# Early band scaling for the pool mixer: first-half norm factor moved to the Pool engine, weight-piece order shifted around the layer-0 gate

A Trainium2 kernel in raw Bass, reviewed for correctness before it was run.

## The reference

~~~python
import jax, jax.numpy as jnp
from jax import lax
import numpy as np
D_MODEL = 1024
BATCH = 1
SEQ = 256
DEPTH = 2
GRID_W = 64
N_HEADS = 8
KV_HEADS = 2
HEAD_DIM = 64
Q_PER_KV = N_HEADS // KV_HEADS
AXIS_DIM = HEAD_DIM // 2
ROPE_THETA = 10000.0
Q_BLOCK = 128
Q_DIM = N_HEADS * HEAD_DIM
KV_DIM = KV_HEADS * HEAD_DIM
CONV_CH = D_MODEL // 2
CONV_WIDTH = 31
IN_PROJ_DIM = Q_DIM + 2 * KV_DIM + 2 * CONV_CH
MIX_DIM = Q_DIM + CONV_CH
POOL_WINDOWS = (2, 4, 8, 16)
POOL_GROUPS = len(POOL_WINDOWS)
POOL_GC = D_MODEL // POOL_GROUPS
FFN_DIM = 2816
N_EXPERTS = 8
TOP_K = 2
EXPERT_DIM = 3584
PLE_DIM = 256
EPS = 1e-6
kernel_name = "hybrid_attn_conv_pool_moe_encoder"
def rms_norm(x, g):
    xf = x.astype(jnp.float32)
    y = xf * lax.rsqrt(jnp.mean(xf * xf, axis=-1, keepdims=True) + EPS)
    return (y * g.astype(jnp.float32)).astype(x.dtype)
def layer_norm(x, g, b):
    xf = x.astype(jnp.float32)
    mu = jnp.mean(xf, axis=-1, keepdims=True)
    var = jnp.mean(jnp.square(xf - mu), axis=-1, keepdims=True)
    y = (xf - mu) * lax.rsqrt(var + EPS)
    return (y * g.astype(jnp.float32) + b.astype(jnp.float32)).astype(x.dtype)
def axial_rope_tables(seq):
    rows = seq // GRID_W
    r = jnp.broadcast_to(jnp.arange(rows, dtype=jnp.float32)[:, None], (rows, GRID_W)).reshape(seq)
    c = jnp.broadcast_to(jnp.arange(GRID_W, dtype=jnp.float32)[None, :], (rows, GRID_W)).reshape(seq)
    inv = ROPE_THETA ** (-jnp.arange(0, AXIS_DIM, 2, dtype=jnp.float32) / AXIS_DIM)
    ang = jnp.concatenate([r[:, None] * inv, c[:, None] * inv], axis=-1)
    return jnp.cos(ang)[None, :, None, :], jnp.sin(ang)[None, :, None, :]
def apply_rope(x, cos, sin):
    xf = x.astype(jnp.float32)
    half = HEAD_DIM // 2
    x1, x2 = xf[..., :half], xf[..., half:]
    return jnp.concatenate([x1 * cos - x2 * sin, x2 * cos + x1 * sin], axis=-1).astype(x.dtype)
def block_attention(q, k, v):
    b, s = q.shape[0], q.shape[1]
    nb = s // Q_BLOCK
    qb = q.reshape(b, nb, Q_BLOCK, KV_HEADS, Q_PER_KV, HEAD_DIM).transpose(1, 0, 2, 3, 4, 5)
    scale = HEAD_DIM ** -0.5
    def one_block(q_blk):
        sc = jnp.einsum('bqhgd,bkhd->bhgqk', q_blk, k).astype(jnp.float32) * scale
        pr = jax.nn.softmax(sc, axis=-1).astype(v.dtype)
        return jnp.einsum('bhgqk,bkhd->bqhgd', pr, v)
    out = lax.map(one_block, qb)
    return out.transpose(1, 0, 2, 3, 4, 5).reshape(b, s, Q_DIM)
def attn_conv_mixer(hn, w_in, q_g, k_g, conv_w, conv_b, cln_g, cln_b, w_out, cos, sin):
    b, s, _ = hn.shape
    proj = jnp.einsum('bsd,de->bse', hn, w_in)
    q = proj[..., :Q_DIM].reshape(b, s, N_HEADS, HEAD_DIM)
    k = proj[..., Q_DIM:Q_DIM + KV_DIM].reshape(b, s, KV_HEADS, HEAD_DIM)
    v = proj[..., Q_DIM + KV_DIM:Q_DIM + 2 * KV_DIM].reshape(b, s, KV_HEADS, HEAD_DIM)
    u = proj[..., Q_DIM + 2 * KV_DIM:]
    q = apply_rope(rms_norm(q, q_g), cos, sin)
    k = apply_rope(rms_norm(k, k_g), cos, sin)
    a_out = block_attention(q, k, v)
    u = u[..., :CONV_CH] * jax.nn.sigmoid(u[..., CONV_CH:])
    u = lax.conv_general_dilated(
        u, conv_w[:, None, :], window_strides=(1,),
        padding=[(CONV_WIDTH // 2, CONV_WIDTH // 2)],
        dimension_numbers=('NWC', 'WIO', 'NWC'),
        feature_group_count=CONV_CH) + conv_b
    c_out = jax.nn.silu(layer_norm(u, cln_g, cln_b))
    mix = jnp.concatenate([a_out, c_out], axis=-1)
    return jnp.einsum('bse,ed->bsd', mix, w_out)
def multiscale_pool_mixer(hn, pool_w, pool_scale):
    b, s, d = hn.shape
    hf = hn.astype(jnp.float32)
    cs = jnp.concatenate([jnp.zeros((b, 1, d), jnp.float32), jnp.cumsum(hf, axis=1)], axis=1)
    t = jnp.arange(s)
    outs = []
    for g, w in enumerate(POOL_WINDOWS):
        left = w // 2
        right = w - 1 - left
        lo = jnp.clip(t - left, 0, s - 1)
        hi = jnp.clip(t + right, 0, s - 1)
        seg = cs[..., g * POOL_GC:(g + 1) * POOL_GC]
        win_sum = seg[:, hi + 1] - seg[:, lo]
        cnt = (hi - lo + 1).astype(jnp.float32)[None, :, None]
        outs.append(win_sum / cnt - hf[..., g * POOL_GC:(g + 1) * POOL_GC])
    y = jnp.stack(outs, axis=2).astype(hn.dtype)
    y = jnp.einsum('bsgc,gcd->bsgd', y, pool_w).reshape(b, s, d)
    return y * pool_scale
def swiglu(h, wg, wu, wd):
    return jnp.einsum('bsf,fd->bsd', jax.nn.silu(jnp.einsum('bsd,df->bsf', h, wg)) * jnp.einsum('bsd,df->bsf', h, wu), wd)
def moe_swiglu(h, router_w, wg, wu, wd):
    logits = jnp.einsum('bsd,de->bse', h, router_w).astype(jnp.float32)
    top_v, top_i = lax.top_k(logits, TOP_K)
    top_p = jax.nn.softmax(top_v, axis=-1)
    gates = jnp.einsum('bske,bsk->bse', jax.nn.one_hot(top_i, N_EXPERTS, dtype=jnp.float32), top_p).astype(h.dtype)
    out = jnp.zeros_like(h)
    for e in range(N_EXPERTS):
        out = out + gates[..., e:e + 1] * swiglu(h, wg[e], wu[e], wd[e])
    return out
def setup_inputs(seed: int = 0) -> dict:
    key = jax.random.key(seed)
    ks = iter(jax.random.split(key, 40))
    n_even = (DEPTH + 1) // 2
    n_odd = DEPTH // 2
    f32 = jnp.float32
    def nrm(shape, scale):
        return jax.random.normal(next(ks), shape, f32) * scale
    def gain(shape):
        return 1.0 + 0.05 * jax.random.normal(next(ks), shape, f32)
    return {
        "x": nrm((BATCH, SEQ, D_MODEL), 1.0),
        "p": nrm((DEPTH, BATCH, SEQ, PLE_DIM), 1.0),
        "norm_mix": gain((DEPTH, D_MODEL)),
        "norm_ffn": gain((DEPTH, D_MODEL)),
        "w_in": nrm((n_even, D_MODEL, IN_PROJ_DIM), D_MODEL ** -0.5),
        "q_norm": gain((n_even, HEAD_DIM)),
        "k_norm": gain((n_even, HEAD_DIM)),
        "conv_w": nrm((n_even, CONV_WIDTH, CONV_CH), CONV_WIDTH ** -0.5),
        "conv_b": nrm((n_even, CONV_CH), 0.02),
        "conv_ln_g": gain((n_even, CONV_CH)),
        "conv_ln_b": nrm((n_even, CONV_CH), 0.02),
        "w_out": nrm((n_even, MIX_DIM, D_MODEL), MIX_DIM ** -0.5),
        "ffn_wg": nrm((n_even, D_MODEL, FFN_DIM), D_MODEL ** -0.5),
        "ffn_wu": nrm((n_even, D_MODEL, FFN_DIM), D_MODEL ** -0.5),
        "ffn_wd": nrm((n_even, FFN_DIM, D_MODEL), FFN_DIM ** -0.5),
        "pool_w": nrm((n_odd, POOL_GROUPS, POOL_GC, POOL_GC), POOL_GC ** -0.5),
        "pool_scale": gain((n_odd, D_MODEL)),
        "router_w": nrm((n_odd, D_MODEL, N_EXPERTS), D_MODEL ** -0.5),
        "moe_wg": nrm((n_odd, N_EXPERTS, D_MODEL, EXPERT_DIM), D_MODEL ** -0.5),
        "moe_wu": nrm((n_odd, N_EXPERTS, D_MODEL, EXPERT_DIM), D_MODEL ** -0.5),
        "moe_wd": nrm((n_odd, N_EXPERTS, EXPERT_DIM, D_MODEL), EXPERT_DIM ** -0.5),
        "ple_norm": gain((DEPTH, D_MODEL)),
        "ple_gate_w": nrm((DEPTH, D_MODEL, D_MODEL), D_MODEL ** -0.5),
        "ple_proj": nrm((DEPTH, PLE_DIM, D_MODEL), PLE_DIM ** -0.5),
    }
def reference(x, p, norm_mix, norm_ffn, w_in, q_norm, k_norm, conv_w, conv_b,
              conv_ln_g, conv_ln_b, w_out, ffn_wg, ffn_wu, ffn_wd, pool_w,
              pool_scale, router_w, moe_wg, moe_wu, moe_wd, ple_norm,
              ple_gate_w, ple_proj):
    cos, sin = axial_rope_tables(x.shape[1])
    h = x
    for i in range(DEPTH):
        j = i // 2
        hn = rms_norm(h, norm_mix[i])
        if i % 2 == 0:
            h = h + attn_conv_mixer(hn, w_in[j], q_norm[j], k_norm[j], conv_w[j], conv_b[j],
                                    conv_ln_g[j], conv_ln_b[j], w_out[j], cos, sin)
            h = h + swiglu(rms_norm(h, norm_ffn[i]), ffn_wg[j], ffn_wu[j], ffn_wd[j])
        else:
            h = h + multiscale_pool_mixer(hn, pool_w[j], pool_scale[j])
            h = h + moe_swiglu(rms_norm(h, norm_ffn[i]), router_w[j], moe_wg[j], moe_wu[j], moe_wd[j])
        gate = jax.nn.sigmoid(jnp.einsum('bsd,de->bse', rms_norm(h, ple_norm[i]), ple_gate_w[i]))
        h = h + gate * jnp.einsum('bsk,kd->bsd', p[i], ple_proj[i])
    return h
_drawn_inputs = setup_inputs
def setup_inputs(seed=0):
    import zlib
    import numpy as np
    out = dict(_drawn_inputs(seed))
    spreads = {}
    factors = {'q_norm': 5.538, 'k_norm': 8.0, 'conv_b': 2.82, 'conv_ln_b': 3.522, 'ple_norm': 2.721}
    for name, (base, spread) in spreads.items():
        noise = np.random.default_rng([zlib.crc32(name.encode()), seed]).standard_normal(out[name].shape)
        drawn = base * np.exp(spread * noise) if base else spread * noise
        out[name] = __import__('jax').numpy.asarray(drawn.astype(out[name].dtype))
    for name, factor in factors.items():
        out[name] = (out[name] * factor).astype(out[name].dtype)
    return out
~~~

## The kernel before

This version passed the check below.

Parts that the change does not touch are left out, as marked.

~~~python
import concourse.bass as bass
import numpy as np
from concourse import mybir
F32 = mybir.dt.float32
F32R = mybir.dt.float32r
I32 = mybir.dt.int32
U32 = mybir.dt.uint32
ALU = mybir.AluOpType
ACT = mybir.ActivationFunctionType
AX = mybir.AxisListType
P = 128
D = 1024
SEQ = 256
T = SEQ // P
KT = D // P
GRID_W = 64
HEADS, KV_HEADS, HEAD_DIM = 8, 2, 64
HALF = HEAD_DIM // 2
QK = (HEADS + KV_HEADS) * HEAD_DIM
CONV_CH, CONV_W = 512, 31
CT = CONV_CH // P
PAD = CONV_W // 2
POOL_WINDOWS = (2, 4, 8, 16)
FFN = 2816
NE, EF = 8, 3584
PLE = 256
EPS = 1e-6
COLS = 512
ROWS = 4
PIECE = 1024
CHUNK = 4 * PIECE
RING = 7
AHEAD = 4
FREE_AFTER = 4
NOWHERE = -1000.0
REACH = max(POOL_WINDOWS) // 2
BAND = P + REACH
C_IDENT, C_IOTA, C_MEAN, C_ONES, C_BEFORE, C_COS, C_SIN, C_TOKEN, C_ROW, C_END = 0, 128, 256, 384, 512, 640, 704, 768, 770, 778
V_GAINS, V_CONV_W = 0, 6 * KT
V_CONV_B = V_CONV_W + CT * CONV_W
V_LN_G, V_LN_B, V_ROUTER = V_CONV_B + CT, V_CONV_B + 2 * CT, V_CONV_B + 3 * CT
V_END = V_ROUTER + KT * NE
# ... lines 43 to 64 left out
DENSE = dense_chunks()
EXPERT = expert_chunks()
RAW = (1, 2, 4, 5)
SCALED = (0, 3)
SHARED = 13
PE_TAPS = tuple((3, k) for k in range(CONV_W)) + tuple((2, k) for k in range(SHARED, CONV_W))
EARLY_TAPS = tuple((c, k) for k in range(13) for c in range(2))
LATE_TAPS = tuple((c, k) for k in range(13, CONV_W) for c in range(2))
LATE_TAPS = tuple(x for n, t in enumerate(LATE_TAPS) for x in ((t,) if n % 2 or n // 2 >= SHARED else (t, (2, n // 2))))
EARLY_DIAGS = 9
ND, NX = len(DENSE), len(EXPERT)
GROUPS = EF // COLS
XP = 4 * NX
MAIN = NE - 1
ITERS = MAIN + NE
COLUMNS = 2 * NE + 1
BLOCKS = ITERS + 1
FIRST = [sum(c[3] for c in DENSE[:n]) for n in range(ND + 1)]
PB = FIRST[ND]
# ... lines 84 to 93 left out
XSLOT = [slot_of(ND + i) for i in range(NX)]
XFILL = [sum(dmas_of(m) for m in range(1, ND) if slot_of(m) == XSLOT[i]) + 1 + sum(XSLOT[q] == XSLOT[i] for q in range(i))
         for i in range(NX)]
PER = NX // RING
LAST = [(name, j, 4) for name, j in EXPERT] + [("proj1", 0, 2), ("gate1", 0, 4), ("gate1", 1, 4)]
NL = len(LAST)
LPIECE = [sum(c[2] for c in LAST[:i]) for i in range(NL + 1)]
LSLOT = [XSLOT[i % NX] for i in range(NL)]
LFILL = [sum(LSLOT[q] == LSLOT[i] for q in range(1, i + 1)) for i in range(NL)]
def last_chunk(q):
    return max(i for i in range(NL) if LPIECE[i] <= q)
def kernel_program(nc, a, out):
    def sb(name, shape, dt=F32):
        return nc.alloc_sbuf_tensor(name, shape, dt)
    def sem(name):
        return nc.alloc_semaphore(name)
# ... lines 110 to 118 left out
    misc = sb("misc", [P, 2048])
    spread = sb("spread", [P, SEQ], F32R)
    tok_of = sb("tok_of", [P, 1], U32)
    row_of = sb("row_of", [P, T, 2], U32)
    cst = sb("cst", [P, C_END])
    vec = sb("vec", [P, V_END])
    gains = vec[:, V_GAINS:V_CONV_W].rearrange("p (i k) -> p i k", k=KT)
    conv_w = vec[:, V_CONV_W:V_CONV_B].rearrange("p (c w) -> p c w", c=CT)
    conv_b, ln_g, ln_b = vec[:, V_CONV_B:V_LN_G], vec[:, V_LN_G:V_LN_B], vec[:, V_LN_B:V_ROUTER]
    rw = vec[:, V_ROUTER:V_END].rearrange("p (k e) -> p k e", k=KT)
    ss = sb("ss", [P, 6, T])
    std = sb("std", [P, 6, T])
    rstd = sb("rstd", [P, 6, T])
    ss_half = sb("ss_half", [P, T, 2])
    half_bias = sb("half_bias", [P, T])
    eps = sb("eps", [P, 1])
    unused = sb("unused", [P, 2])
    s_small = sb("s_small", [P, 64])
    qk_scale = sb("qk_scale", [P, 2 * 20])
    rw_hi = sb("rw_hi", [P, KT, NE], F32R)
    rw_lo = sb("rw_lo", [P, KT, NE], F32R)
    rt = sb("rt", [P, 160])
    idx8 = sb("idx8", [P, T, 8], U32)
    slot_tab = sb("slot_tab", [P, T, COLUMNS])
    most = sb("most", [P, 1], I32)
    slot_tab_late = sb("slot_tab_late", [P, T * NE])
    ident = cst[:, C_IDENT:C_IOTA]
    iota = cst[:, C_IOTA:C_MEAN]
    mean_mat = cst[:, C_MEAN:C_ONES]
    ones_mat = cst[:, C_ONES:C_BEFORE]
    before_mat = cst[:, C_BEFORE:C_COS]
# ... lines 150 to 202 left out
    x_rows = nc.dram_tensor("x_rows", (SEQ, D), F32, kind="Internal").ap()
    y_rows = nc.dram_tensor("y_rows", (BLOCKS * P, D), F32, kind="Internal").ap()
    Y = nc.alloc_psum_tensor("Y", [P, 4, 512], F32)
    G = nc.alloc_psum_tensor("G", [P, 4, 512], F32)
# ... lines 207 to 223 left out
    tr_done, nhi_done, nlo_done = sem("tr_done"), sem("nhi_done"), sem("nlo_done")
    qkv_copied, qk_ss, qk_std, qk_rot = sem("qkv_copied"), sem("qk_ss"), sem("qk_std"), sem("qk_rot")
    qk_tr, qk_tr_copied = sem("qk_tr"), sem("qk_tr_copied")
    sig_done, glu_done, pads_set = sem("sig_done"), sem("glu_done"), sem("pads_set")
    conv_v = [sem(f"conv_v{c}") for c in range(3)]
    diag_a, conv_mm, conv_out = sem("diag_a"), sem("conv_mm"), sem("conv_out")
    table_set, q_sq, k_sq, k_zero = sem("table_set"), sem("q_sq"), sem("k_sq"), sem("k_zero")
    sc_done, neg_done, exp_done, nrm_done = sem("sc_done"), sem("neg_done"), sem("exp_done"), sem("nrm_done")
    pt_done, pt_copied, o_done, o_hi, o_lo = sem("pt_done"), sem("pt_copied"), sem("o_done"), sem("o_hi"), sem("o_lo")
    mean_mm, cent_done, sq_done, var_mm = sem("mean_mm"), sem("cent_done"), sem("sq_done"), sem("var_mm")
    lnstd_done, lnn_done, silu_c, c_hi, c_lo = sem("lnstd_done"), sem("lnn_done"), sem("silu_c"), sem("c_hi"), sem("c_lo")
    factor_d, factor_mm, factor_out, fscaled = sem("factor_d"), sem("factor_mm"), sem("factor_out"), sem("fscaled")
    fsilu, fmul, fhi, flo = sem("fsilu"), sem("fmul"), sem("fhi"), sem("flo")
    ptok_tr, p_hi, p_lo, sig_gate, gated = sem("ptok_tr"), sem("p_hi"), sem("p_lo"), sem("sig_gate"), sem("gated")
    gate_add, half_sq, bias_set, band_scaled = sem("gate_add"), sem("half_sq"), sem("bias_set"), sem("band_scaled")
    pool_scaled, pooled = sem("pool_scaled"), sem("pooled")
    bank_done = sem("bank_done")
    rw_hi_done, rw_lo_done, logit_mm, route_v, gap_exp = sem("rw_hi_done"), sem("rw_lo_done"), sem("logit_mm"), sem("route_v"), sem("gap_exp")
    logit_out, logit_tr = sem("logit_out"), sem("logit_tr")
    mask_done, rank_mm, tabs_done = sem("mask_done"), sem("rank_mm"), sem("tabs_done")
    pick_done = sem("pick_done")
    row_step = sem("row_step")
    gath_mm, xhi_done, xlo_done = sem("gath_mm"), sem("xhi_done"), sem("xlo_done")
    xsilu, xmul = sem("xsilu"), sem("xmul")
    at_mm, at_hi, at_lo = sem("at_mm"), sem("at_hi"), sem("at_lo")
    gain_in, x_rows_in, y_rows_in = sem("gain_in"), sem("x_rows_in"), sem("y_rows_in")
    row_scaled, x_scaled = sem("row_scaled"), sem("x_scaled")
    tok_mm, tok_out, x_row_in = sem("tok_mm"), sem("tok_out"), sem("x_row_in")
    y_out, rows_made, pair_add = sem("y_out"), sem("rows_made"), sem("pair_add")
    y_zero = sem("y_zero")
    pair_in = [sem(f"pair_in{t}") for t in range(T)]
# ... lines 255 to 286 left out
    def _(sp):
# ... lines 288 to 290 left out
        for t in range(T):
            sp.dma_start(h[:, t, :], a["x"][0, t * P:(t + 1) * P, :]).then_inc(x_in[t], 16)
        def load_ab(n, first, last, done):
            dst = ring[:, slot_of(n), :].rearrange("p (k h n) -> p k h n", k=KT, h=2)
            for half in range(2):
                at = 768 + half * CONV_CH + DENSE[n][2] * 256
                sp.dma_start(dst[:, first:last, half, :], w_in[:, first:last, at:at + 256]).then_inc(done, 16)
        for s in range(4):
            load_ab(0, 2 * s, 2 * s + 2, first_in[s])
        for n, chunk in enumerate(DENSE):
# ... lines 301 to 310 left out
            load(slot_of(n), *dense_source(*chunk))
        def expert_loads(first, last, base):
            with sp.Fori(first, last) as it:
                for i, (name, j) in enumerate(EXPERT):
# ... lines 315 to 327 left out
        def last_load(i):
            src, rows, width = last_source(i)
            dst = ring[:, LSLOT[i], 0:rows * width].rearrange("p (r n) -> p r n", r=rows)
            sp.dma_start(dst, src).then_inc(last_in[LSLOT[i]] if i else slot_in[LSLOT[i]], 16)
        def last_head(done):
            for i in range(RING + 1):
                sp.wait_ge(lo_done, PB + done * XP + 4 * (i - RING + 1))
                last_load(i)
        expert_loads(0, MAIN, 0)
# ... lines 337 to 352 left out
    def _(act):
# ... lines 354 to 359 left out
        did = [0]
        def hi_upto(last):
            while did[0] <= min(last, PB - 1):
                n = did[0]
# ... lines 364 to 367 left out
                if n >= PB - 2:
                    act.wait_ge(pool_scaled, 2 + 3 * (n - PB + 2))
                off = (n - FIRST[c]) * PIECE
                filled, value = (slot_in[s], 16 * fills_of(c)) if c else (first_in[n], 32)
                hi(n, filled, value, ring[:, s, off:off + PIECE])
                did[0] += 1
            for q in range(max(did[0] - PB, 0), last - PB + 1):
                act.wait_ge(pe_piece, PB + q - AHEAD + 1)
                hi(PB + q, slot_in[XSLOT[0]], 16 * XFILL[0], ring[:, XSLOT[0], q * PIECE:(q + 1) * PIECE])
                did[0] += 1
        def norm(i):
            act.activation(std[:, i, 0:1], eps[:, 0:1], ACT.Sqrt).then_inc(warm, 1)
            act.wait_ge(warm, i + 1)
            for t in range(T):
                act.wait_ge(h_ready, T * i + t + 1) if i else act.wait_ge(x_in[t], 16)
                act.activation(tok[:, t, :], h[:, t, :], ACT.Square, accum_out=ss[:, i, t:t + 1]).then_inc(ss_done, 1)
                act.wait_ge(ss_done, T * i + t + 1)
                act.activation(std[:, i, t:t + 1], ss[:, i, t:t + 1], ACT.Sqrt, bias=eps[:, 0:1], scale=1.0 / D).then_inc(std_done, 1)
        def norm_hi(i, bank=G8):
            for k in range(KT):
                act.wait_ge(tr_done, KT * i + (k | 1) + 1)
                act.activation(xT_hi[:, k, :], bank[:, k, :], ACT.Copy, scale=gains[:, i, k:k + 1]).then_inc(nhi_done, 1)
        act.wait_ge(eps_set, 1)
        norm(0)
# ... lines 392 to 396 left out
        def diagonals(last):
            while made[0] < min(last, len(PE_TAPS)):
                c, k = PE_TAPS[made[0]]
                act.activation(diag_of(made[0]), ident, ACT.Copy, scale=conv_w[:, c, k:k + 1]).then_inc(diag_a, 1)
                made[0] += 1
        hi_upto(2 + AHEAD)
# ... lines 403 to 416 left out
        act.wait_ge(qk_ss, 1)
        act.activation(s_small[:, 20:40], s_small[:, 0:20], ACT.Sqrt, bias=eps[:, 0:1], scale=1.0 / HEAD_DIM).then_inc(qk_std, 1)
        act.activation(unused[:, 1:2], eps[:, 0:1], ACT.Sigmoid)
        hi_upto(11 + AHEAD)
# ... lines 421 to 450 left out
        act.wait_ge(conv_mm, 1)
        act.activation(conv[:, 3, :], G[:, 3, 0:SEQ], ACT.Identity, bias=conv_b[:, 3:4]).then_inc(conv_out, 1)
        act.wait_ge(cent_done, 1)
        act.activation(ln_sq, conv, ACT.Square).then_inc(sq_done, 1)
        hi_upto(14 + AHEAD)
        act.wait_ge(var_mm, 1)
        act.activation(ln_std, G[:, 1, 0:SEQ], ACT.Sqrt, bias=eps[:, 0:1]).then_inc(lnstd_done, 1)
        act.wait_ge(lnn_done, 1)
        for c in range(CT + 1):
            if c < CT:
                act.activation(ln_out[:, c, :], conv[:, c, :], ACT.Silu, bias=ln_b[:, c:c + 1], scale=ln_g[:, c:c + 1]).then_inc(silu_c, 1)
            if c:
                act.wait_ge(silu_c, c)
# ... lines 464 to 474 left out
        last_group = max(c[2] for c in DENSE if c[0] == "ffn_wg")
        act.wait_ge(std_done, T * 2)
        for i in range(2):
            for t in range(T):
# ... lines 479 to 495 left out
        def gate(gate_end):
            act.activation(unused[:, 0:1], eps[:, 0:1], ACT.Sigmoid)
            act.wait_ge(rstd_done, T * 3)
            def sigmoid(b):
                if b < 2 * T - 1:
                    act.wait_ge(bank_done, 3 * 2 + b + 1)
                else:
                    act.wait_ge(pe_piece, gate_end)
                act.activation(tok[:, b // 2, (b % 2) * 512:(b % 2 + 1) * 512], Y[:, b, :], ACT.Sigmoid,
                               scale=rstd[:, 2, b // 2:b // 2 + 1]).then_inc(sig_gate, 1)
            def square(b):
                t, c = b // 2, slice((b % 2) * 512, (b % 2 + 1) * 512)
                act.wait_ge(gate_add, b + 1)
                act.activation(tok[:, t, c], h[:, t, c], ACT.Square, accum_out=ss_half[:, t, b % 2:b % 2 + 1]).then_inc(half_sq, 1)
            sigmoid(0)
            sigmoid(1)
            square(0)
            sigmoid(2)
            sigmoid(3)
            act.activation(std[:, 3, 0:1], eps[:, 0:1], ACT.Sqrt).then_inc(warm, 1)
            act.wait_ge(warm, 4)
            square(1)
            act.wait_ge(half_sq, 2)
            act.wait_ge(bias_set, 1)
            act.activation(std[:, 3, 0:1], ss_half[:, 0, 1:2], ACT.Sqrt, bias=half_bias[:, 0:1], scale=1.0 / D).then_inc(std_done, 1)
            square(2)
            square(3)
            act.wait_ge(half_sq, 2 * T)
            act.wait_ge(bias_set, 2)
            act.activation(std[:, 3, 1:2], ss_half[:, 1, 1:2], ACT.Sqrt, bias=half_bias[:, 1:2], scale=1.0 / D).then_inc(std_done, 1)
            act.sem_inc(ss_done, T)
        g0 = [n for n in range(ND) if DENSE[n][0] == "proj0"][0]
        norm_hi(2, Y8)
        for g, c0, c1, at in pool_scale:
            act.dma_start(at, a["pool_scale"][0:1, g * 256 + c0:g * 256 + c1].broadcast_to([P, c1 - c0])).then_inc(scale_in, 16)
        act.dma_start(bands, a["bands"].rearrange("p (t g n) -> p t g n", t=T, g=4)).then_inc(band_in, 16)
        hi_upto(FIRST[g0 + 1] - 1 + AHEAD)
        norm(2)
        hi_upto(PB - 1)
        gate(FIRST[g0 + 3])
        hi_upto(PB + 1)
        norm_hi(3)
        act.activation(rw_hi[:, :, :], rw, ACT.Copy).then_inc(rw_hi_done, 1)
        hi_upto(PB - 2 + AHEAD)
        norm_hi(4)
        norm(4)
        hi_upto(PB - 1 + AHEAD)
        act.wait_ge(route_v, 1)
        act.activation(rt[:, 48:50], rt[:, 46:48], ACT.Exp).then_inc(gap_exp, 1)
        for c in range(2):
            act.activation(Y[:, c, :], cst[:, 0:512], ACT.Copy, scale=0.0)
        act.activation(unused[:, 0:1], eps[:, 0:1], ACT.Silu)
        act.dma_start(gain_row, a["ffn_gain"][0:1, :].broadcast_to([P, D])).then_inc(gain_in, 16)
        for k in range(KT):
            act.wait_ge(gath_mm, 1 + k // 4)
            ins = act.activation(xg_hi[:, k, :], xg_bank[k // 4][:, (k % 4) * P:(k % 4 + 1) * P], ACT.Copy, scale=gains[:, 4, k:k + 1])
            if k % 4 == 3:
                ins.then_inc(xhi_done, 1)
        def gathered_hi(half, value):
            act.wait_ge(gath_mm, value)
            act.activation(xg_hi[:, 4 * half:4 * half + 4, :], xg_bank[half].rearrange("p (k n) -> p k n", k=4),
                           ACT.Copy).then_inc(xhi_done, 1)
        def experts(first, last, extra):
            with act.Fori(first, last) as it:
                for q in range(XP):
                    n = q + AHEAD
                    c, nxt = (n // 4) % NX, n // XP
                    act.wait_ge(pe_piece, it * XP + (PB + q + 1))
                    if n % 4 == 0:
                        act.wait_ge(slot_in[XSLOT[c]], it * (16 * PER) + 16 * (XFILL[c] + PER * nxt))
# ... lines 566 to 630 left out
        act.activation(unused[:, 1:2], eps[:, 0:1], ACT.Sigmoid)
        act.wait_ge(rstd_done, T * 6)
        for b in range(2 * T):
            if b < 2 * T - 1:
# ... lines 635 to 637 left out
            act.activation(tok[:, b // 2, (b % 2) * 512:(b % 2 + 1) * 512], Y[:, b, :], ACT.Sigmoid,
                           scale=rstd[:, 5, b // 2:b // 2 + 1]).then_inc(sig_gate, 1)
    @block.vector
    def _(dve):
        chain = [0]
        def link(ins):
            chain[0] += 1
            ins.then_inc(chain_v, 1)
# ... lines 646 to 649 left out
        did = [0]
        def lo_upto(last):
            while did[0] <= last:
                n = did[0]
# ... lines 654 to 660 left out
                did[0] += 1
        def factor(i, t):
            dve.wait_ge(std_done, T * i + t + 1)
            dve.reciprocal(rstd[:, i, t:t + 1], std[:, i, t:t + 1]).then_inc(rstd_done, 1)
        def norm(i):
            for t in range(T):
                factor(i, t)
                dve.wait_ge(rstd_done, T * i + t + 1)
                dve.tensor_scalar(tok[:, t, :], h[:, t, :], rstd[:, i, t:t + 1], None, ALU.mult).then_inc(tok_done, 1)
        def norm_lo(i, bank=G8, first=0, last=KT):
            for k in range(first, last):
                dve.wait_ge(nhi_done, KT * i + (k | 1) + 1)
                dve.scalar_tensor_tensor(out=xT_lo[:, k, :], in0=bank[:, k, :], scalar=gains[:, i, k:k + 1],
                                         in1=xT_hi[:, k, :].bitcast(F32), op0=ALU.mult, op1=ALU.subtract).then_inc(nlo_done, 1)
        def add_rows(i, use, end):
            for t in range(T):
                dve.wait_ge(bank_done, 3 * use + 2) if t == 0 else dve.wait_ge(pe_piece, end)
                dve.tensor_tensor(h[:, t, :], h[:, t, :], Y[:, 2 * t:2 * t + 2, :].rearrange("p b n -> p (b n)"),
                                  ALU.add).then_inc(h_ready, 1)
            dve.wait_ge(h_ready, T * (i + 1))
        dve.memset(eps[:, :], EPS).then_inc(eps_set, 1)
        norm(0)
        dve.sem_inc(h_ready, T)
# ... lines 684 to 691 left out
        def tap(c, k):
            if k == 0:
                dve.tensor_scalar(conv[:, c, :], upad[:, c, 0:SEQ], conv_w[:, c, 0:1], conv_b[:, c:c + 1],
                                  ALU.mult, ALU.add).then_inc(conv_v[c], 1)
            else:
                dve.wait_ge(conv_v[c], k)
                dve.scalar_tensor_tensor(out=conv[:, c, :], in0=upad[:, c, k:k + SEQ], scalar=conv_w[:, c, k:k + 1],
                                         in1=conv[:, c, :], op0=ALU.mult, op1=ALU.add).then_inc(conv_v[c], 1)
        early, late = list(EARLY_TAPS), list(LATE_TAPS)
        def taps(todo, n):
# ... lines 702 to 710 left out
        taps(early, 2)
        def rope_of(src, heads, first):
            for m, c in ((0, 0), (1, 1), (2, 1), (3, 0)):
                ins = dve.tensor_tensor(rope[:, m, :, first:first + heads, :], src[:, :, :, c, :],
                                        table[:, :, first:first + heads, m, :], ALU.mult)
            link(ins)
        def rotated(dst, heads, first, c):
            m, op = ((0, ALU.subtract), (2, ALU.add))[c]
            return dve.tensor_tensor(dst, rope[:, m, :, first:first + heads, :], rope[:, m + 1, :, first:first + heads, :], op)
# ... lines 720 to 775 left out
        dve.wait_ge(conv_v[2], SHARED)
        dve.tensor_tensor(conv[:, 2, :], conv[:, 2, :], G[:, 2, 0:SEQ], ALU.add).then_inc(conv_v[2], 1)
        dve.wait_ge(mean_mm, 1)
        dve.tensor_tensor(conv, conv, G[:, 0, 0:SEQ].unsqueeze(1).broadcast_to([P, CT, SEQ]), ALU.subtract).then_inc(cent_done, 1)
# ... lines 780 to 791 left out
        for t in range(T):
            factor(1, t)
        dve.wait_ge(rstd_done, T * 2)
        for t in range(T):
            dve.tensor_scalar(factor_diag[:, t, :], ident, rstd[:, 1, t:t + 1], None, ALU.mult).then_inc(factor_d, 1)
        def p_low(i):
            dve.wait_ge(p_hi, i + 1)
# ... lines 799 to 801 left out
        for n in range(6, ND):
# ... lines 803 to 811 left out
            if name == "ffn_wg":
                if j:
                    dve.wait_ge(flo, j)
                dve.wait_ge(factor_out, 1)
                dve.wait_ge(pe_piece, FIRST[n + 1])
                dve.tensor_tensor(ffn_act[:, 0:pieces, :], G8[:, 0:pieces, :],
                                  factor_row.unsqueeze(1).broadcast_to([P, pieces, SEQ]), ALU.mult).then_inc(fscaled, 1)
            if name == "ffn_wu":
                b = 4 * (j % 2)
                dve.wait_ge(pe_piece, FIRST[n + 1])
                dve.wait_ge(fsilu, j + 1)
                dve.tensor_tensor(ffn_act[:, 0:pieces, :], ffn_act[:, 0:pieces, :], G8[:, 4:4 + pieces, :], ALU.mult).then_inc(fmul, 1)
                dve.wait_ge(fhi, j + 1)
                dve.tensor_tensor(mT_lo[:, b:b + pieces, :], ffn_act[:, 0:pieces, :], mT_hi[:, b:b + pieces, :].bitcast(F32),
                                  ALU.subtract).then_inc(flo, 1)
        g0 = [n for n in range(ND) if DENSE[n][0] == "proj0"][0]
        for t in range(T):
            dve.wait_ge(bank_done, 3 * 1 + 2) if t == 0 else dve.wait_ge(pe_piece, FIRST[g0])
            dve.scalar_tensor_tensor(out=h[:, t, :], in0=Y[:, 2 * t:2 * t + 2, :].rearrange("p b n -> p (b n)"),
                                     scalar=rstd[:, 1, t:t + 1], in1=h[:, t, :], op0=ALU.mult, op1=ALU.add).then_inc(h_ready, 1)
        dve.wait_ge(h_ready, T * 3)
        def gate(i):
            for b in range(2 * T):
                t, c = b // 2, slice((b % 2) * 512, (b % 2 + 1) * 512)
                dve.wait_ge(sig_gate, 2 * T * i + b + 1)
                link(dve.tensor_tensor(tok[:, t, c], tok[:, t, c], G[:, b, :], ALU.mult))
                ins = dve.tensor_tensor(h[:, t, c], h[:, t, c], tok[:, t, c], ALU.add)
                ins.then_inc(gated if i else gate_add, 1)
                if i == 0 and b % 2:
                    dve.wait_ge(half_sq, b)
                    dve.tensor_scalar(half_bias[:, t:t + 1], ss_half[:, t, 0:1], 1.0 / D, EPS, ALU.mult, ALU.add).then_inc(bias_set, 1)
        lo_upto(FIRST[g0] - 1 + AHEAD)
        norm_lo(2, Y8)
        lo_upto(FIRST[g0 + 1] - 1 + AHEAD)
        for t in range(T):
            factor(2, t)
        dve.wait_ge(scale_in, 16 * len(pool_scale))
        dve.wait_ge(slot_in[slot_of(ND - 1)], 16 * fills_of(ND - 1))
        for s in range(2):
            lo_upto(FIRST[g0 + 3] - 3 + s)
            for g, c0, c1, scale in pool_scale:
                if g // 2 == s:
                    at = ring[:, slot_of(ND - 1), g * 512:(g + 1) * 512].rearrange("p (k n) -> p k n", k=2)[:, :, c0:c1]
                    dve.tensor_tensor(at, at, scale.unsqueeze(1).broadcast_to([P, 2, c1 - c0]), ALU.mult).then_inc(pool_scaled, 1)
        lo_upto(PB - 1)
        gate(0)
        dve.wait_ge(gate_add, 2 * T)
        dve.sem_inc(h_ready, T)
        dve.wait_ge(band_in, 16)
        for t in range(T):
            factor(3, t)
            dve.wait_ge(rstd_done, T * 3 + t + 1)
            dve.tensor_scalar(bands[:, t, :, :], bands[:, t, :, :], rstd[:, 3, t:t + 1], None, ALU.mult).then_inc(band_scaled, 1)
        lo_upto(PB)
        norm_lo(3, G8, 0, KT // 2)
        lo_upto(PB + 1)
        norm_lo(3, G8, KT // 2, KT)
        dve.wait_ge(rw_hi_done, 1)
        dve.tensor_tensor(rw_lo[:, :, :], rw, rw_hi[:, :, :].bitcast(F32), ALU.subtract).then_inc(rw_lo_done, 1)
        for s in range(2):
            c = slice(s * 512, (s + 1) * 512)
            dve.wait_ge(pe_piece, PB - 1 + s)
            for t in range(T):
                dve.tensor_tensor(h[:, t, c], h[:, t, c], Y[:, 2 * t + s, :], ALU.add).then_inc(h_ready if s else pooled, 1)
        norm_lo(4)
        for t in range(T):
            factor(4, t)
        dve.wait_ge(rstd_done, T * 5)
        logit = rt[:, 0:16].rearrange("p (t e) -> p t e", t=T)
        best = rt[:, 16:32].rearrange("p (t e) -> p t e", t=T)
        idxf = rt[:, 32:36].rearrange("p (t e) -> p t e", t=T)
# ... lines 883 to 908 left out
        link(ins)
        dve.tensor_tensor(mask, hot1, hot2, ALU.add).then_inc(mask_done, 1)
        dve.wait_ge(gap_exp, 1)
        link(dve.tensor_scalar(one_more, ex, 1.0, None, ALU.add))
# ... lines 913 to 952 left out
        def gathered_lo(half, value):
            dve.wait_ge(xhi_done, value)
            dve.tensor_tensor(xg_lo[:, 4 * half:4 * half + 4, :], xg_bank[half].rearrange("p (k n) -> p k n", k=4),
                              xg_hi[:, 4 * half:4 * half + 4, :].bitcast(F32), ALU.subtract).then_inc(xlo_done, 1)
        def experts(first, last, extra):
            with dve.Fori(first, last) as it:
                for q in range(XP):
# ... lines 960 to 963 left out
                    if name == "moe_wu" and s == 3:
                        dve.wait_ge(pe_piece, it * XP + (PB + q + 1))
                        dve.wait_ge(xsilu, it * GROUPS + (j + 1))
                        dve.tensor_tensor(x_act, x_act, G[:, 1, :], ALU.mult).then_inc(xmul, 1)
                    dve.wait_ge(hi_done, it * XP + (PB + n + 1))
                    lo(PB + n, ring[:, XSLOT[c], (n % 4) * PIECE:(n % 4 + 1) * PIECE])
                    def at_low(j):
# ... lines 971 to 993 left out
        def add_pair(c, t):
# ... lines 995 to 997 left out
            dve.scalar_tensor_tensor(out=h[:, t, :], in0=tok[:, t, :], scalar=(p1, p2)[c][:, t:t + 1], in1=h[:, t, :],
                                     op0=ALU.mult, op1=ALU.add).then_inc(pair_add, 1)
        def last_expert():
            for q in range(XP):
# ... lines 1002 to 1023 left out
            for t in range(T):
                dve.wait_ge(scat_mm, t + 1)
                dve.wait_ge(pair_add, T + t + 1)
                dve.scalar_tensor_tensor(out=h[:, t, :], in0=Y[:, 2 * t:2 * t + 2, :].rearrange("p b n -> p (b n)"),
                                         scalar=last_gate[:, t:t + 1], in1=h[:, t, :], op0=ALU.mult, op1=ALU.add).then_inc(h_ready, 1)
            last(XP + AHEAD)
            norm_lo(5, Y8)
# ... lines 1031 to 1045 left out
            experts(MAIN, ITERS, 1)
            last_expert()
        gate(1)
    @block.gpsimd
    def _(pool):
        pool.memset(upad[:, :, 0:PAD], 0.0)
        pool.memset(upad[:, :, PAD + SEQ:], 0.0).then_inc(pads_set, 1)
        pool.memset(kT[:, :, :, :], 0.0).then_inc(k_zero, 1)
        pool.wait_ge(cst_in, 16)
        pool.wait_ge(qk_gain_in, 16)
        gain = qk_gain.rearrange("p (n c f) -> p n c f", c=2, f=HALF)
        for t in range(T):
            for m, (angle, c) in enumerate(((cos, 0), (sin, 1), (cos, 1), (sin, 0))):
                pool.tensor_tensor(table[:, t, :, m, :], gain[:, :, c, :],
                                   angle[:, t, :].unsqueeze(1).broadcast_to([P, QK // HEAD_DIM, HALF]), ALU.mult).then_inc(table_set, 1)
        pool.wait_ge(tabs_done, 1)
        pool.wait_ge(gain_in, 16)
        pool.wait_ge(h_ready, T * 5)
        pool.wait_ge(pooled, T)
        for t in range(T):
            pool.tensor_scalar(tok[:, t, :], h[:, t, :], rstd[:, 4, t:t + 1], None, ALU.mult).then_inc(row_scaled, 1)
        for t in range(T):
            pool.wait_ge(row_scaled, t + 1)
            pool.tensor_tensor(tok[:, t, :], tok[:, t, :], gain_row, ALU.mult).then_inc(x_scaled, 1)
        for t in range(T):
            pool.wait_ge(x_scaled, t + 1)
            pool.dma_start(x_rows[t * P:(t + 1) * P, :], tok[:, t, :]).then_inc(x_rows_in, 16)
        pool.wait_ge(x_scaled, T)
        pool.memset(y_sb, 0.0).then_inc(y_zero, 1)
        pool.wait_ge(y_zero, 1)
        pool.dma_start(y_rows[0:P, :], y_sb).then_inc(y_rows_in, 16)
# ... lines 1077 to 1105 left out
        def gather(value):
            pool.wait_ge(tok_out, value)
            pool.wait_ge(gath_mm, value + value)
            pool.indirect_dma_start(x_row, None, x_rows, bass.IndirectOffsetOnAxis(tok_of[:, 0:1], 0)).then_inc(x_row_in, 16)
        def experts(first, last, extra):
            for it in range(first, last):
                store(it, it + 1)
# ... lines 1113 to 1135 left out
    def _(pe):
        def piece(n, last):
            last.then_inc(pe_piece, 1)
        def three(dst, s_hi, s_lo, m_hi, m_lo, start, stop):
            pe.matmul(dst, s_hi, m_hi, start=start, stop=False, skip_group_check=True)
            pe.matmul(dst, s_lo, m_hi, start=False, stop=False, skip_group_check=True)
            return pe.matmul(dst, s_hi, m_lo, start=False, stop=stop, skip_group_check=True)
        def unread(bank, count):
            for _ in range(count):
                pe.matmul(bank, xT_hi[:, 0, 0:P], xT_hi[:, 0:2, :], start=True, stop=True)
        def norm(i, bank=G8):
            src = h if i in RAW else tok
            for half in range(2):
                for t in range(T):
                    if i == 4 and half == 0:
                        pe.wait_ge(pooled, t + 1)
                    elif i in RAW:
                        pe.wait_ge(h_ready, T * i + t + 1)
# ... lines 1154 to 1171 left out
        def cols_channels(n0, pieces, bank0, width, i):
# ... lines 1173 to 1185 left out
            return ins
        def rows(n, s_hi, s_lo, bank, first, last):
            pe.wait_ge(lo_done, n + 1)
            w_hi, w_lo = hi_ring[:, n % AHEAD, :], lo_ring[:, n % AHEAD, :]
# ... lines 1190 to 1196 left out
            return ins
        def bank_rows(n, tiles):
            for b in range(2 * T):
                t, c = b // 2, b % 2
# ... lines 1201 to 1249 left out
        ab_channels(10, 1, range(3, 4))
        def conv_taps(first, last):
            for n in range(first, min(last, len(PE_TAPS))):
                c, k = PE_TAPS[n]
# ... lines 1254 to 1339 left out
                pe.wait_ge(factor_out, 1)
                pe.wait_ge(flo, j + 1)
                if j == last_group:
                    b = 4 * (j % 2)
                    last_rows(FIRST[n], [(mT_hi[:, b + f, :], mT_lo[:, b + f, :]) for f in range(2)], Y)
                    continue
                for f in range(pieces):
                    b = 4 * (j % 2) + f
                    rows(FIRST[n] + f, mT_hi[:, b, :], mT_lo[:, b, :], Y, j == 0 and f == 0, False)
        def ple(first):
            pe.wait_ge(p_lo, 2)
            rows(first, pT_hi[0][:, 0], pT_lo[0][:, 0], G, True, False)
            norm(2, Y8)
            rows(first + 1, pT_hi[0][:, 1], pT_lo[0][:, 1], G, False, True)
            pe.wait_ge(nlo_done, KT * 3)
            for k in range(KT - 2):
                rows(first + 2 + k, xT_hi[:, k, :], xT_lo[:, k, :], Y, k == 0, False)
            bank_rows(first + KT, [(xT_hi[:, k, :], xT_lo[:, k, :]) for k in range(KT - 2, KT)])
        ple(FIRST[[n for n in range(ND) if DENSE[n][0] == "proj0"][0]])
        pe.wait_ge(sig_gate, 2)
        unread(Y[:, 0, :], 10)
        for t in range(T):
            pe.wait_ge(band_scaled, t + 1)
            for k in range(KT):
                ins = pe.matmul(G8[:, k, t * (SEQ - BAND):t * (SEQ - BAND) + BAND], h[:, t, k * P:(k + 1) * P], bands[:, t, k // 2, :],
                                start=(t == 0 and k % 2 == 0), stop=(t == T - 1), skip_group_check=True)
                if t == T - 1:
                    ins.then_inc(tr_done, 1)
        for s in range(2):
            n = FIRST[ND - 1] + s
            pe.wait_ge(lo_done, n + 1)
            w_hi, w_lo = piece_at(hi_ring, n, 256), piece_at(lo_ring, n, 256)
            for r in range(4):
                g, k = 2 * s + r // 2, 4 * s + r
                pe.wait_ge(nlo_done, KT * 3 + k + 1)
                for t in range(T):
                    ins = three(Y[:, 2 * t + g // 2, (g % 2) * 256:(g % 2 + 1) * 256], xT_hi[:, k, t * P:(t + 1) * P],
                                xT_lo[:, k, t * P:(t + 1) * P], w_hi[:, r, :], w_lo[:, r, :], k % 4 == 0, k % 2 == 1)
            piece(n, ins)
        norm(4)
# ... lines 1380 to 1428 left out
        def act_transposes():
            for f in range(4):
                ins = pe.transpose(G[:, 2, f * P:(f + 1) * P], x_act[:, f * P:(f + 1) * P], ident)
            return ins
        def experts(first, last, extra):
            with pe.Fori(first, last) as it:
                def transposes(j):
# ... lines 1436 to 1467 left out
        def last_head(done, gathered):
            for s in range(4):
                pe.wait_ge(lo_done, PB + done * XP + s + 1)
                if s % 2 == 0:
                    pe.wait_ge(xlo_done, 2 * gathered - 1 + s // 2)
                up_piece(0, PB + s, s).then_inc(last_piece, 1)
        def last_transposes(j):
            pe.wait_ge(last_mul, j + 1)
            if j:
                pe.wait_ge(last_at_lo, j)
            act_transposes().then_inc(last_at_mm, 1)
        def last_rows_of(q, s_hi, s_lo, bank, first, last):
            pe.wait_ge(last_lo, q - AHEAD + 1)
            w_hi, w_lo = hi_ring[:, q % AHEAD, :], lo_ring[:, q % AHEAD, :]
# ... lines 1482 to 1587 left out
_INS = ["x", "p", "w_in", "w_out", "ffn_wg", "ffn_wu", "ffn_wd", "pool_w", "pool_scale", "moe_wg", "moe_wu", "moe_wd",
        "ple_gate_w", "ple_proj"]
def kernel(**inputs):
# ... lines 1591 to 1600 left out
    a = {n[3:]: nc.dram_tensor(n, x.shape, mybir.dt.from_np(x.dtype), kind="ExternalInput").ap() for n, x in arrays.items()}
    out = nc.dram_tensor("out_0", (1, SEQ, D), F32, kind="ExternalOutput").ap()
# ... lines 1603 to 1606 left out
~~~

## The change

The change shortens the wait between the layer-0 gate and the pool mixer's band matmuls. Token tile 0 gets its norm factor inside the gate: Vector forms mean plus epsilon, and Pool raises it to -0.5, so `bands[:, 0]` is scaled and its matmuls start while tile 1 is still being normalised. Tile 1 keeps the Scalar `Sqrt` plus Vector reciprocal, with its band scaling split into two halves. Gate rows now finish with three pieces bank by bank, and the last pool piece and first expert pieces are prepared after the gate.

~~~diff
--- before.py
+++ after.py
@@ -130,8 +130,9 @@
     std = sb("std", [P, 6, T])
     rstd = sb("rstd", [P, 6, T])
     ss_half = sb("ss_half", [P, T, 2])
     half_bias = sb("half_bias", [P, T])
+    minus_half = sb("minus_half", [P, 1])
     eps = sb("eps", [P, 1])
     unused = sb("unused", [P, 2])
     s_small = sb("s_small", [P, 64])
     qk_scale = sb("qk_scale", [P, 2 * 20])
@@ -235,9 +236,9 @@
     factor_d, factor_mm, factor_out, fscaled = sem("factor_d"), sem("factor_mm"), sem("factor_out"), sem("fscaled")
     fsilu, fmul, fhi, flo = sem("fsilu"), sem("fmul"), sem("fhi"), sem("flo")
     ptok_tr, p_hi, p_lo, sig_gate, gated = sem("ptok_tr"), sem("p_hi"), sem("p_lo"), sem("sig_gate"), sem("gated")
     gate_add, half_sq, bias_set, band_scaled = sem("gate_add"), sem("half_sq"), sem("bias_set"), sem("band_scaled")
-    pool_scaled, pooled = sem("pool_scaled"), sem("pooled")
+    pool_scaled, pooled, power_set = sem("pool_scaled"), sem("pooled"), sem("power_set")
     bank_done = sem("bank_done")
     rw_hi_done, rw_lo_done, logit_mm, route_v, gap_exp = sem("rw_hi_done"), sem("rw_lo_done"), sem("logit_mm"), sem("route_v"), sem("gap_exp")
     logit_out, logit_tr = sem("logit_out"), sem("logit_tr")
     mask_done, rank_mm, tabs_done = sem("mask_done"), sem("rank_mm"), sem("tabs_done")
@@ -510,31 +511,29 @@
             sigmoid(0)
             sigmoid(1)
             square(0)
             sigmoid(2)
+            square(1)
             sigmoid(3)
             act.activation(std[:, 3, 0:1], eps[:, 0:1], ACT.Sqrt).then_inc(warm, 1)
             act.wait_ge(warm, 4)
-            square(1)
-            act.wait_ge(half_sq, 2)
-            act.wait_ge(bias_set, 1)
-            act.activation(std[:, 3, 0:1], ss_half[:, 0, 1:2], ACT.Sqrt, bias=half_bias[:, 0:1], scale=1.0 / D).then_inc(std_done, 1)
             square(2)
             square(3)
             act.wait_ge(half_sq, 2 * T)
             act.wait_ge(bias_set, 2)
             act.activation(std[:, 3, 1:2], ss_half[:, 1, 1:2], ACT.Sqrt, bias=half_bias[:, 1:2], scale=1.0 / D).then_inc(std_done, 1)
+            act.sem_inc(std_done, 1)
             act.sem_inc(ss_done, T)
         g0 = [n for n in range(ND) if DENSE[n][0] == "proj0"][0]
         norm_hi(2, Y8)
         for g, c0, c1, at in pool_scale:
             act.dma_start(at, a["pool_scale"][0:1, g * 256 + c0:g * 256 + c1].broadcast_to([P, c1 - c0])).then_inc(scale_in, 16)
         act.dma_start(bands, a["bands"].rearrange("p (t g n) -> p t g n", t=T, g=4)).then_inc(band_in, 16)
         hi_upto(FIRST[g0 + 1] - 1 + AHEAD)
         norm(2)
+        hi_upto(PB - 2)
+        gate(FIRST[g0 + 3])
         hi_upto(PB - 1)
-        gate(FIRST[g0 + 3])
-        hi_upto(PB + 1)
         norm_hi(3)
         act.activation(rw_hi[:, :, :], rw, ACT.Copy).then_inc(rw_hi_done, 1)
         hi_upto(PB - 2 + AHEAD)
         norm_hi(4)
@@ -836,11 +835,18 @@
                 dve.wait_ge(sig_gate, 2 * T * i + b + 1)
                 link(dve.tensor_tensor(tok[:, t, c], tok[:, t, c], G[:, b, :], ALU.mult))
                 ins = dve.tensor_tensor(h[:, t, c], h[:, t, c], tok[:, t, c], ALU.add)
                 ins.then_inc(gated if i else gate_add, 1)
-                if i == 0 and b % 2:
-                    dve.wait_ge(half_sq, b)
-                    dve.tensor_scalar(half_bias[:, t:t + 1], ss_half[:, t, 0:1], 1.0 / D, EPS, ALU.mult, ALU.add).then_inc(bias_set, 1)
+                if i == 0 and b == 2:
+                    dve.wait_ge(half_sq, 2)
+                    link(dve.tensor_scalar(half_bias[:, 0:1], ss_half[:, 0, 0:1], ss_half[:, 0, 1:2], D * EPS, ALU.add, ALU.add))
+                    dve.tensor_scalar(half_bias[:, 0:1], half_bias[:, 0:1], 1.0 / D, None, ALU.mult).then_inc(bias_set, 1)
+                if i == 0 and b == 3:
+                    dve.wait_ge(rstd_done, T * 3 + 1)
+                    dve.wait_ge(band_in, 16)
+                    dve.tensor_scalar(bands[:, 0, :, :], bands[:, 0, :, :], rstd[:, 3, 0:1], None, ALU.mult).then_inc(band_scaled, 1)
+                    dve.wait_ge(half_sq, 3)
+                    dve.tensor_scalar(half_bias[:, 1:2], ss_half[:, 1, 0:1], 1.0 / D, EPS, ALU.mult, ALU.add).then_inc(bias_set, 1)
         lo_upto(FIRST[g0] - 1 + AHEAD)
         norm_lo(2, Y8)
         lo_upto(FIRST[g0 + 1] - 1 + AHEAD)
         for t in range(T):
@@ -852,20 +858,19 @@
             for g, c0, c1, scale in pool_scale:
                 if g // 2 == s:
                     at = ring[:, slot_of(ND - 1), g * 512:(g + 1) * 512].rearrange("p (k n) -> p k n", k=2)[:, :, c0:c1]
                     dve.tensor_tensor(at, at, scale.unsqueeze(1).broadcast_to([P, 2, c1 - c0]), ALU.mult).then_inc(pool_scaled, 1)
-        lo_upto(PB - 1)
+        lo_upto(PB - 2)
         gate(0)
         dve.wait_ge(gate_add, 2 * T)
         dve.sem_inc(h_ready, T)
-        dve.wait_ge(band_in, 16)
-        for t in range(T):
-            factor(3, t)
-            dve.wait_ge(rstd_done, T * 3 + t + 1)
-            dve.tensor_scalar(bands[:, t, :, :], bands[:, t, :, :], rstd[:, 3, t:t + 1], None, ALU.mult).then_inc(band_scaled, 1)
-        lo_upto(PB)
+        dve.wait_ge(std_done, T * 3 + 1)
+        dve.reciprocal(rstd[:, 3, 1:2], std[:, 3, 1:2]).then_inc(rstd_done, 1)
+        dve.wait_ge(rstd_done, T * 4)
+        dve.tensor_scalar(bands[:, 1, 0:2, :], bands[:, 1, 0:2, :], rstd[:, 3, 1:2], None, ALU.mult).then_inc(band_scaled, 1)
+        dve.tensor_scalar(bands[:, 1, 2:4, :], bands[:, 1, 2:4, :], rstd[:, 3, 1:2], None, ALU.mult).then_inc(band_scaled, 1)
         norm_lo(3, G8, 0, KT // 2)
-        lo_upto(PB + 1)
+        lo_upto(PB - 1)
         norm_lo(3, G8, KT // 2, KT)
         dve.wait_ge(rw_hi_done, 1)
         dve.tensor_tensor(rw_lo[:, :, :], rw, rw_hi[:, :, :].bitcast(F32), ALU.subtract).then_inc(rw_lo_done, 1)
         for s in range(2):
@@ -1057,8 +1062,12 @@
         for t in range(T):
             for m, (angle, c) in enumerate(((cos, 0), (sin, 1), (cos, 1), (sin, 0))):
                 pool.tensor_tensor(table[:, t, :, m, :], gain[:, :, c, :],
                                    angle[:, t, :].unsqueeze(1).broadcast_to([P, QK // HEAD_DIM, HALF]), ALU.mult).then_inc(table_set, 1)
+        pool.memset(minus_half[:, :], -0.5).then_inc(power_set, 1)
+        pool.wait_ge(power_set, 1)
+        pool.wait_ge(bias_set, 1)
+        pool.tensor_tensor(rstd[:, 3, 0:1], half_bias[:, 0:1], minus_half[:, :], ALU.pow).then_inc(rstd_done, 1)
         pool.wait_ge(tabs_done, 1)
         pool.wait_ge(gain_in, 16)
         pool.wait_ge(h_ready, T * 5)
         pool.wait_ge(pooled, T)
@@ -1351,17 +1360,20 @@
             rows(first, pT_hi[0][:, 0], pT_lo[0][:, 0], G, True, False)
             norm(2, Y8)
             rows(first + 1, pT_hi[0][:, 1], pT_lo[0][:, 1], G, False, True)
             pe.wait_ge(nlo_done, KT * 3)
-            for k in range(KT - 2):
+            for k in range(KT - 3):
                 rows(first + 2 + k, xT_hi[:, k, :], xT_lo[:, k, :], Y, k == 0, False)
-            bank_rows(first + KT, [(xT_hi[:, k, :], xT_lo[:, k, :]) for k in range(KT - 2, KT)])
+            bank_rows(first + KT - 1, [(xT_hi[:, k, :], xT_lo[:, k, :]) for k in range(KT - 3, KT)])
         ple(FIRST[[n for n in range(ND) if DENSE[n][0] == "proj0"][0]])
         pe.wait_ge(sig_gate, 2)
-        unread(Y[:, 0, :], 10)
-        for t in range(T):
-            pe.wait_ge(band_scaled, t + 1)
+        unread(Y[:, 0, :], 4)
+        for t in range(T):
+            if t:
+                unread(Y[:, 0, :], 4)
             for k in range(KT):
+                if k in (0, KT // 2):
+                    pe.wait_ge(band_scaled, 1 + (k // 4 + 1 if t else 0))
                 ins = pe.matmul(G8[:, k, t * (SEQ - BAND):t * (SEQ - BAND) + BAND], h[:, t, k * P:(k + 1) * P], bands[:, t, k // 2, :],
                                 start=(t == 0 and k % 2 == 0), stop=(t == T - 1), skip_group_check=True)
                 if t == T - 1:
                     ins.then_inc(tr_done, 1)
~~~

## The check

The check is the build for the chip, then a run in the instruction-level simulator with its race detector on. The run must end, and the outputs must be finite and agree with the reference within bounds. The ways it can end:

A. it passes
B. a data race: two accesses to the same memory (SBUF, PSUM or DRAM) that nothing orders, a PSUM bank conflict among them
C. a semaphore race: a wait that different increments can meet, or an increment or clear that is not ordered with a wait and can change what the wait sees
D. deadlock or hang: instructions wait on each other for ever, whether the build finds the cycle, the simulator stops, or the run times out
E. NaN or inf turns up in an output or on the way
F. wrong values: finite, but they differ from the reference by more than the check allows
G. a read of memory that was never written or still holds another tile's data, or an access out of bounds
H. the build refuses the kernel: no space, an operand or instruction that the hardware rules do not allow, or a check of the builder such as low-precision accumulation
I. the chip stops the program with an error

## The review, before the run

**Piece rings (`hi_ring`, `lo_ring`, AHEAD = 4).** Let F = `FIRST[g0]`. The waits imply F+2 for the gate, F+10 = PB-2 for the pool chunk, and PB = F+12.
- `bank_rows` now holds F+7, F+8 and F+9 together.
- Piece PB-2 takes the slot of F+6, which an ordinary `rows` call finishes, so `hi_upto(PB - 2)` before the gate cannot block.
- Piece PB-1 takes the slot of F+7, which is free only in the last bank. Both engines moved it behind the gate, which is right.
- Vector's `lo_upto(PB - 1)` sits between the halves of `norm_lo(3)`. PE needs `lo_done` PB only for the second pool piece, so there is no cycle.
- The expert pieces not prepared here are caught up by the later `hi_upto` and presumably by a hidden `lo_upto`.
- `bank_rows` is hidden but takes a list; three tiles should work.

**Gate order.**
- Scalar runs sigmoid 0, 1, square 0, sigmoid 2, square 1, sigmoid 3, squares 2 and 3.
- Vector at b=2 needs `half_sq` 2, which needs `gate_add` 2, already given.
- At b=3 it needs `rstd_done` 7, which Pool supplies after `bias_set` 1. It then needs `half_sq` 3, which needs `gate_add` 3.
- No cycle. Pool had nothing owed before `tabs_done`.

**`rstd_done` with two producers.** Six Vector increments precede `bias_set` 1, Pool adds the seventh, and Vector adds the eighth only after waiting for 7. Scalar's wait for 6 precedes `square(1)`, hence precedes Pool's increment. Safe.

**Bands, G, Y, h.**
- `band_scaled` 1 follows Vector's last read of G at b=3, so the tile-0 matmuls may overwrite G.
- PE waits for 1 in tile 0, then 2 and 3 in tile 1, matching bands 0:2 and 2:4 through `k // 2`.
- `unread` writes Y bank 0 after `sig_gate` 2. It reads `xT_hi` before the `tr_done` that lets Scalar overwrite it. Safe.

**Numerics.** (ss0 + ss1 + D·EPS)/D raised to -0.5 is the right factor. The `link` orders the in-place second step. `minus_half` is waited for through `power_set`. The legality of `ALU.pow` on Pool is not shown here; it is a small build risk.

**`std_done`: the least trusted place.** Before the gate the count is T·3 = 6. The gate then issues:

`act.activation(std[:, 3, 1:2], ...).then_inc(std_done, 1)`
`act.sem_inc(std_done, 1)`

Vector then does `dve.wait_ge(std_done, T * 3 + 1)` and `dve.reciprocal(rstd[:, 3, 1:2], std[:, 3, 1:2])`. The threshold is 7, and two increments can each supply it.

The activation's increment fires on completion. The bare `sem_inc` is sequencer work. The Trainium skill's page "PSUM — Partial Sum Buffer" says the sequencer waits only until earlier instructions are dispatched, so a standalone increment is no completion signal. With no wait between the two, the bare increment can bring the count from 6 to 7 while the `Sqrt` is in flight.

Nothing else protects the read. Vector itself supplies `bias_set` 2, the last thing Scalar waits for, so Vector is likely already sitting at the wait. `std[:, 3, 1:2]` has not been written earlier in the code shown; the warm-up writes only column 0. An early pass would read unwritten memory.

The older bare increments do not have this shape. `act.sem_inc(ss_done, T)` follows waits on every earlier `ss_done` increment. `dve.sem_inc(h_ready, T)` follows `dve.wait_ge(h_ready, T * 3)` and `dve.wait_ge(gate_add, 2 * T)`. The old code also gave `std_done` both counts from activations. Waiting for T·4, or having Scalar wait for 7 before the bare increment, would close it.

The remaining doubt is whether the simulator treats a bare increment as ordered behind the activation. If so, this passes. If not, the report is an ambiguous wait, or a data race on `std`.

Chances: A 33%, B 14%, C 40%, D 3%, E 2%, F 2%, G 2%, H 4%, I 0%.

Forecast: C

## The result

The version read memory that it had not written, or went out of bounds.

~~~text
RuntimeError: Attempt to read data for sbuf tensor std (id: 22) accessed memory that's uninitialized
~~~

## The repair

A later version passed the same check. Against the failing version:

~~~diff
--- before.py
+++ after.py
@@ -514,20 +514,20 @@
             sigmoid(2)
             square(1)
             sigmoid(3)
             act.activation(std[:, 3, 0:1], eps[:, 0:1], ACT.Sqrt).then_inc(warm, 1)
             act.wait_ge(warm, 4)
             square(2)
             square(3)
             act.wait_ge(half_sq, 2 * T)
             act.wait_ge(bias_set, 2)
+            act.sem_inc(std_done, 1)
             act.activation(std[:, 3, 1:2], ss_half[:, 1, 1:2], ACT.Sqrt, bias=half_bias[:, 1:2], scale=1.0 / D).then_inc(std_done, 1)
-            act.sem_inc(std_done, 1)
             act.sem_inc(ss_done, T)
         g0 = [n for n in range(ND) if DENSE[n][0] == "proj0"][0]
         norm_hi(2, Y8)
         for g, c0, c1, at in pool_scale:
             act.dma_start(at, a["pool_scale"][0:1, g * 256 + c0:g * 256 + c1].broadcast_to([P, c1 - c0])).then_inc(scale_in, 16)
         act.dma_start(bands, a["bands"].rearrange("p (t g n) -> p t g n", t=T, g=4)).then_inc(band_in, 16)
         hi_upto(FIRST[g0 + 1] - 1 + AHEAD)
         norm(2)
         hi_upto(PB - 2)
@@ -857,19 +857,19 @@
             lo_upto(FIRST[g0 + 3] - 3 + s)
             for g, c0, c1, scale in pool_scale:
                 if g // 2 == s:
                     at = ring[:, slot_of(ND - 1), g * 512:(g + 1) * 512].rearrange("p (k n) -> p k n", k=2)[:, :, c0:c1]
                     dve.tensor_tensor(at, at, scale.unsqueeze(1).broadcast_to([P, 2, c1 - c0]), ALU.mult).then_inc(pool_scaled, 1)
         lo_upto(PB - 2)
         gate(0)
         dve.wait_ge(gate_add, 2 * T)
         dve.sem_inc(h_ready, T)
-        dve.wait_ge(std_done, T * 3 + 1)
+        dve.wait_ge(std_done, T * 4)
         dve.reciprocal(rstd[:, 3, 1:2], std[:, 3, 1:2]).then_inc(rstd_done, 1)
         dve.wait_ge(rstd_done, T * 4)
         dve.tensor_scalar(bands[:, 1, 0:2, :], bands[:, 1, 0:2, :], rstd[:, 3, 1:2], None, ALU.mult).then_inc(band_scaled, 1)
         dve.tensor_scalar(bands[:, 1, 2:4, :], bands[:, 1, 2:4, :], rstd[:, 3, 1:2], None, ALU.mult).then_inc(band_scaled, 1)
         norm_lo(3, G8, 0, KT // 2)
         lo_upto(PB - 1)
         norm_lo(3, G8, KT // 2, KT)
         dve.wait_ge(rw_hi_done, 1)
         dve.tensor_tensor(rw_lo[:, :, :], rw, rw_hi[:, :, :].bitcast(F32), ALU.subtract).then_inc(rw_lo_done, 1)
~~~

## Which parts matter

Each of these was run through the same check:

- only the part of the repair at lines 523 to 524 (from `act.activation(std[:, 3, 1:2], ss_half[:, 1, 1:2], ACT.Sqrt, bias=half`) of the failing version: read memory that it had not written, or went out of bounds, as before
- only the part of the repair at lines 866 to 866 (from `dve.wait_ge(std_done, T * 3 + 1)`) of the failing version: passed the check

## Why

The fault is the pairing of two increments with a wait that only one of them has to meet. In the gate, Scalar issues:

`act.activation(std[:, 3, 1:2], ss_half[:, 1, 1:2], ACT.Sqrt, ...).then_inc(std_done, 1)`
`act.sem_inc(std_done, 1)`

Later in its own program, Vector issues:

`dve.wait_ge(std_done, T * 3 + 1)`
`dve.reciprocal(rstd[:, 3, 1:2], std[:, 3, 1:2])`

With T = 2 the threshold is 7. The first wait in Scalar's gate is `act.wait_ge(rstd_done, T * 3)`. Those six reciprocals each followed a `std_done` wait, so the count is already 6. The gate adds two, and either one lifts it to 7.

The activation's increment comes at completion. The bare `sem_inc` has no operand in `std`, and no wait stands between it and the `Sqrt` before it. It can therefore raise the count to 7 while the `Sqrt` is still running.

Vector is close by. It gives `bias_set` 2, which Scalar's last wait needs, and then has only `dve.wait_ge(gate_add, 2 * T)` and an increment of `h_ready` before its wait.

In the code shown, this `Sqrt` is the only writer of `std[:, 3, 1:2]` before the reciprocal. The warm-up activation writes `std[:, 3, 0:1]`, and the norms write other values of the middle index. An early reciprocal therefore reads bytes never written, which is the message: "sbuf tensor std (id: 22) accessed memory that's uninitialized".

The kernel before did not have this shape. Both gate counts of `std_done` came from activations, and `factor(3, 1)` waited for 8.

The runs of parts decide which line matters:

- `dve.wait_ge(std_done, T * 4)` alone passes. It is the cure. Eight needs both increments, so the activation's completion must be among them, whichever comes first. No later increment can stand in: the next ones come from `norm(4)`, which waits for `h_ready` counts that Vector gives only after this point.
- Moving `act.sem_inc(std_done, 1)` ahead of the activation does not help alone; it fails as before. With the wait still at 7, the bare increment now meets it before the `Sqrt` is even issued. Once the wait is 8 the order of the two is immaterial.

The wait cures the fault rather than silencing the check, because it orders the read behind the write.

The rest of the change is untouched in the run that passed: Pool's `ALU.pow`, the split band scaling, the new gate order and the shifted weight pieces. None of it caused this failure.

The message names the tensor but not the instruction or the column. That the reciprocal is the reader follows from the one-line run that passed. The evidence does not show whether the race or semaphore checks would also have objected had the column held old data.

## On a chip

It would probably do harm on a chip: the reciprocal could take whatever `std[:, 3, 1:2]` held before, giving tile 1's bands a wrong factor and the pool mixer wrong values, with nothing in the code to detect it. This rests on the Trainium skill's page "PSUM — Partial Sum Buffer", which says semaphore instructions run on the sequencer, which waits only for earlier instructions to be dispatched. No chip run is shown.

## The review in hindsight

The review found the cause but chose the wrong letter. It named `std_done` the least trusted place, worked out that either increment takes the count from 6 to 7, and offered "Waiting for T·4" as a way to close it. That is the line that passes alone. Its other remedy, a Scalar wait for 7 before the bare increment, was not run.

The step that went wrong is the last: "If not, the report is an ambiguous wait, or a data race on `std`." Two paragraphs earlier it had written "An early pass would read unwritten memory", and it had checked that the warm-up writes only column 0. Yet G got 2% and C got 40%.

It assumed without checking that the semaphore or race checker would speak before the memory check. The code gave ground for G: the only writer shown for that column is the `Sqrt` being overtaken, so an early read meets memory that was never written, and a check of written memory can stop the run at that access, as it did here. Nothing printed before the run says which check speaks first.

The 33% given to a pass rested on the bare increment being ordered behind the activation. No line of code provides that order, and the skill page the review cited says the opposite of the chip. The review's doubt was about the simulator, and the run settled it the same way.

## What to carry to other kernels

When a producer is moved to another engine and a bare `sem_inc` is added to keep a semaphore's later totals right, revisit every wait the bare increment can meet. Where the only signal that data is written is the completion increment of the instruction writing it, a wait that guards that data must be high enough that this increment has to be included. Moving the bare increment before or after the writer, with no wait between them, does not repair a threshold that either can meet. Then ask what the bytes hold if the wait passes early: a location with no earlier writer can show up in the simulator as an uninitialized read, while on a chip the read would return whatever the bytes held.
